# Transformer trunk with mixed attention and gated convolutional feed-forward layers

A Trainium2 kernel in Tile, and a series of changes to it. Each change is traced through the code, then its result is given.

Each layer runs a mixer (attention items interleaved with dense projections, then gates, branch products and `w_o`) and then a feed-forward part with a three-tap convolution, GELU and a gated product. The dense products use operands split into `hi` and `lo` F32R tiles, accumulate three matmul terms in PSUM banks, and are drained by the scalar and vector engines. In `ffn`, units 0 and 1 are plain; every later `up(j)` replaces the eight block products by seven, using sums of weight blocks and the sums of activation blocks `S[1]` to `S[4]`. Generators set the order in which the code is traced: `chain` advances the following unit once at the start of a pass and once at each `"turn"`, and `drive` interleaves two streams. Tile derives all semaphores and hands out the tagged slots: `wh` and `wl` four each, `wr` and `ql` two each, `bias` and `ot` one each, and two PSUM banks per tag.

## The inputs

The reference program's inputs, by name, type and shape:

~~~text
x: float32 [1, 1024, 1024]
norm1: float32 [2, 1024]
w_in: float32 [2, 1024, 5120]
b_gate: float32 [2, 2048]
w_br: float32 [2, 512, 1024]
w_o: float32 [2, 1024, 1024]
norm2: float32 [2, 1024]
w_up: float32 [2, 1024, 5632]
conv_w: float32 [2, 3, 2816]
conv_b: float32 [2, 2816]
w_down: float32 [2, 2816, 1024]
norm_f: float32 [1024]
~~~

## The kernel

This version passes the check below. Parts that the changes do not touch are left out, as marked.

~~~python
import concourse.bass as bass
import concourse.tile as tile
from concourse import mybir
from concourse._compat import with_exitstack
from concourse.masks import make_identity
F32 = mybir.dt.float32
F32R = mybir.dt.float32r
I32 = mybir.dt.int32
BF16 = mybir.dt.bfloat16
AF = mybir.ActivationFunctionType
ALU = mybir.AluOpType
PSUM = bass.MemoryType.PSUM
DRAM = bass.MemoryType.DRAM
P = 128
T = 1024
D = 1024
KD = D // P
HF = 512
DFF = 2816
NF = DFF // P
W_A = 768
OFF_QA, OFF_KA, OFF_VA = 0, W_A, 2 * W_A
OFF_QB, OFF_KB, OFF_VB = 2304, 2560, 2816
OFF_G = 3072
SCALE = 0.125
FAR = 1e30
SLOPES = [2.0 ** (-8.0 * h / 12) for h in range(1, 13)]
EPS = 1e-6
GRP = 2
NRAW = 2
PT = 5
WARM = 6
RATE = (0.7, 0.85, 1.0, 0.9)
AHEAD = 200
def f32(ap):
    return ap.bitcast(F32)
@with_exitstack
def trunk_kernel(ctx, tc, x, norm1, w_in, b_gate, w_br, w_o, norm2, w_up, conv_w, conv_b, w_down, norm_f, out, depth=None, probe=None):
# ... lines 39 to 42 left out
    cp = ctx.enter_context(tc.tile_pool(name="cp", bufs=1))
    sb = ctx.enter_context(tc.tile_pool(name="sb", bufs=1))
    ps = ctx.enter_context(tc.tile_pool(name="ps", bufs=2, space=PSUM))
    dr = ctx.enter_context(tc.tile_pool(name="dr", bufs=1, space=DRAM))
    ident = cp.tile([P, P], F32, name="ident")
    make_identity(nc, ident)
    ones = cp.tile([P, 1], F32, name="ones")
    pool.memset(ones, 1.0)
    eps = cp.tile([P, 1], F32, name="eps")
    pool.memset(eps, EPS)
    zero = cp.tile([P, 1], F32, name="zero")
    pool.memset(zero, 0.0)
    mask_b = cp.tile([P, P], BF16, name="mask_b")
    base0 = cp.tile([P, 256], BF16, name="base0")
    base2 = cp.tile([P, 256], BF16, name="base2")
    def masks():
        t = [sb.tile([P, 256], F32, tag="pt", bufs=PT, name=f"msk{i}") for i in range(3)]
# ... lines 60 to 66 left out
        rem = sb.tile([P, 256], I32, tag="pt", bufs=PT, name="rem")
# ... lines 68 to 72 left out
    g1 = cp.tile([P, 1, KD], F32, name="g1")
    g2 = cp.tile([P, 1, KD], F32, name="g2")
    bg = cp.tile([P, 1, 16], F32, name="bg")
    cw = cp.tile([P, 3, NF], F32, name="cw")
    cb = cp.tile([P, 1, NF], F32, name="cb")
    def columns(dst, src, raw):
        rows = src.shape[0] * (src.shape[1] // P)
        nc.sync.dma_start(raw[:rows, :], src.rearrange("a (c p) -> (a c) p", p=P))
        yield
        pt = ps.tile([P, 512], F32, tag="t", name="pt_c")
        pe.transpose(pt[:, :rows], raw[:rows, :], ident[:rows, :rows])
        dve.tensor_copy(dst.rearrange("p a c -> p (a c)"), pt[:, :rows])
    xs = [dr.tile([P, KD, HF], F32, name=f"xs{n}") for n in range(2)]
    gs = dr.tile([KD, 2, P, 2, HF], F32, name="gs")
    dn = [dr.tile([4, T], F32, name=f"dn{i}") for i in range(2)]
    df = [dr.tile([4, T], F32, name=f"df{i}") for i in range(2)]
    def bank(tag, name):
        return ps.tile([P, 512], F32, tag=tag, name=name)
    def small(name, dtype=F32):
        return sb.tile([P, 512], dtype, tag="pt", bufs=PT, name=name)
    def big(name, dtype=F32):
        return sb.tile([P, 2, T], dtype, tag="e8", bufs=6, name=name)
    def split(hi, lo, src):
        act.copy(hi, src)
        dve.tensor_tensor(lo, src, f32(hi), ALU.subtract)
    def weights(src, cols):
        per = 512 // cols
        got = []
        src = src.rearrange("(k p) n -> p k n", p=P)
        for r in range(0, KD, per):
            raw = sb.tile([P, per, cols], F32, tag="wr", bufs=NRAW, name="w_raw")
            nc.sync.dma_start(raw, src[:, r : r + per, :])
            hi = sb.tile([P, per, cols], F32R, tag="wh", bufs=4, name="w_hi")
            lo = sb.tile([P, per, cols], F32R, tag="wl", bufs=4, name="w_lo")
            split(hi, lo, raw)
            got += [(hi[:, i, :], lo[:, i, :]) for i in range(per)]
        return got
    def product(o, pairs, first=True, last=True):
        n = len(pairs)
        quantum = 2 * 512 // o.shape[-1]
        for i, ((lh, ll), (rh, rl)) in enumerate(pairs):
            pe.matmul(o, lh, rh, start=(first and i == 0), stop=False)
            pe.matmul(o, lh, rl, start=False, stop=False)
            pe.matmul(o, ll, rh, start=False, stop=(last and i == n - 1))
            if i % quantum == quantum - 1 and i < n - 1:
                yield
    def drive(side, main, ratio, lead=0):
        due = 0.0
        for _ in range(lead):
            next(main, 0)
        for _ in side:
            due += ratio
            while due >= 1.0:
                due -= 1.0
                if next(main, 0) == 0:
                    due = -1e9
        for _ in main:
            pass
    def relay(*units, primed=False):
        if not primed:
            next(units[0])
        for i, u in enumerate(units):
            if i + 1 < len(units):
                next(units[i + 1])
            yield from u
    class Dense:
        def __init__(self):
            self.main, self.fill, self.done = [], [], set()
            self.now = self.nxt = None
            self.due = 0.0
        def choose(self):
            if self.main and self.main[0][1] <= self.done:
                name, _, gen = self.main.pop(0)
            elif self.fill:
                name, gen = None, self.fill.pop(0)
            else:
                return None
            next(gen)
            return name, gen
        def step(self):
            while True:
                if self.now is None:
                    self.now = self.nxt or self.choose()
                    if self.now is None:
                        return False
                    self.nxt = self.choose()
                if next(self.now[1], 0) != 0:
                    return True
                self.done.add(self.now[0])
                self.now = None
        def advance(self, rate):
            self.due += rate
            while self.due >= 1.0:
                self.due -= 1.0
                if not self.step():
                    self.due = 0.0
        def until(self, names):
            while not set(names) <= self.done:
                assert self.step(), (names, self.done)
        def finish(self):
            while self.step():
                pass
# ... lines 175 to 194 left out
            def late(f=micro[-1][1], name=name):
                f()
                dense.done.add(name)
            nxt, nmicro = [], None
            pending = items[i + 1] if i + 1 < len(items) else None
            def begin():
                nonlocal pending, nxt, nmicro
                if pending and set(pending[1]) <= dense.done:
                    nxt, nmicro = pending[4]()
                    pending = None
# ... lines 205 to 230 left out
    H = [[None, None], [None, None]]
    def h_part(n, k):
        return H[n][0][:, k, :], H[n][1][:, k, :]
    def new_h(n):
        H[n] = [
            sb.tile([P, KD, HF], F32R, tag=f"hh{n}", name=f"hh{n}"),
            sb.tile([P, KD, HF], F32R, tag=f"hl{n}", name=f"hl{n}"),
        ]
    X = [None, None]
    def new_x(n):
        X[n] = sb.tile([P, KD, HF], F32, tag=f"x{n}", name=f"x{n}")
    ACC = [None, None]
    def norm_add(n, e):
        if e == 0:
            ACC[n] = sb.tile([P, 2, HF], F32, tag="ql", bufs=2, name="nrm")
        acc, sq = ACC[n][:, 0, :], ACC[n][:, 1, :]
        act.activation(sq if e else acc, X[n][:, e, :], AF.Square)
        if e:
            pool.tensor_tensor(acc, acc, sq, ALU.add)
    def norm(n, gain):
        acc = ACC[n][:, 0, :]
        ss = sb.tile([P, 8], F32, tag="ss", bufs=2, name="ss")
# ... lines 253 to 273 left out
    R = {}
    def values(key, l, off, tag, tiled):
        w = weights(w_in[l][:, off : off + 256], 256)
        yield
        vt = R[key] = sb.tile([P, 8, 4, P], F32R, tag=tag, name="v_" + tag)
# ... lines 279 to 296 left out
    def view(t, tiled, n):
        if tiled:
            return t.rearrange("p (r n j) -> p n r j", r=4, n=2)[:, n, :, :]
        return t[:, n * HF : (n + 1) * HF]
    def grid(o, tiled):
        return o.rearrange("p (j r) -> p r j", r=4) if tiled else o
    def keys_half(kt, w, n, tiled):
        o = bank("ps", "k_ps")
        yield from product(o, [(w[k], h_part(n, k)) for k in range(KD)])
        og = grid(o, tiled)
        ka, kb = view(kt[:, 0, :], tiled, n), view(kt[:, 1, :], tiled, n)
        act.copy(ka[0:64], og[0:64])
        act.copy(kb[64:128], og[64:128])
        dve.tensor_tensor(ka[64:128], og[0:64], f32(ka[0:64]), ALU.subtract)
        dve.tensor_tensor(kb[0:64], og[64:128], f32(kb[64:128]), ALU.subtract)
        yield
    def queries_half(q, w, n, tiled, scale):
        qt, ql = q
        o = bank("ps", "q_ps")
        yield from product(o, [(w[k], h_part(n, k)) for k in range(KD)])
        og = grid(o, tiled)
        qa, qb, qv = (view(a, tiled, n) for a in (qt[:, 0, :], qt[:, 1, :], ql))
        for q2, src in ((qa, og[0:64]), (qb, og[64:128])):
            act.mul(q2[0:64], src, scale)
            act.mul(q2[64:128], src, scale)
        dve.scalar_tensor_tensor(qv[0:64], og[0:64], scale, f32(qa[0:64]), ALU.mult, ALU.subtract)
        dve.scalar_tensor_tensor(qv[64:128], og[64:128], scale, f32(qb[64:128]), ALU.mult, ALU.subtract)
        yield
    def keys(key, l, off, tiled):
        w = weights(w_in[l][:, off : off + P], P)
        yield
        kt = R[key] = big("kt", F32R)
        for n in range(2):
            yield from keys_half(kt, w, n, tiled)
    def queries(key, l, off, tiled, scale):
        w = weights(w_in[l][:, off : off + P], P)
        yield
        q = R[key] = (big("qt", F32R), sb.tile([P, T], F32R, tag="ql", bufs=2, name="ql"))
        for n in range(2):
            yield from queries_half(q, w, n, tiled, scale)
    def keys_queries(kk, kq, l, offk, offq, scale):
        wk = weights(w_in[l][:, offk : offk + P], P)
        wq = weights(w_in[l][:, offq : offq + P], P)
        yield
        kt = R[kk] = big("kt", F32R)
        q = R[kq] = (big("qt", F32R), sb.tile([P, T], F32R, tag="ql", bufs=2, name="ql"))
        for n in range(2):
            yield from keys_half(kt, wk, n, False)
            yield from queries_half(q, wq, n, False, scale)
    def scores(o, s, q, k, qs, ks):
        qt, ql = q
        r = slice(64 * s, 64 * s + 64)
        pe.matmul(o, qt[:, s, qs], k[:, s, ks], start=True, stop=False, skip_group_check=True)
        pe.matmul(o, ql[r, qs], k[r, s, ks], start=False, stop=True, skip_group_check=True)
    def parts(src, n, name):
        hi, lo = small(name + "h", F32R), small(name + "l", F32R)
        with tc.high_priority(offset=AHEAD):
            split(hi[:, :n], lo[:, :n], src[:, :n])
        return hi, lo
    def fold(dst, o):
        n = o.shape[-1]
        tmp = small("fold")
        with tc.high_priority(offset=AHEAD):
            act.copy(tmp[0:64, :n], o[64:128, :])
            dve.tensor_tensor(dst, o[0:64, :], tmp[0:64, :n], ALU.add)
    def stick_item(pr, s, qp):
# ... lines 363 to 367 left out
        def score(a):
            i = 2 * qp + a
            L = P * (i + 1)
            bt = rows[a] = sb.tile([P, T], F32, tag="p4", bufs=4, name="beta")
# ... lines 372 to 385 left out
        def blocks(kb):
            return [(j, a) for j in range(2) for a in range(2) if kb + j <= 2 * qp + a]
        def turn(kb):
            tp = bank("t", "sb_t")
            todo = blocks(kb)
            for c, (j, a) in enumerate(todo):
                pe.transpose(tp[:, c * P : c * P + P], rows[a][:, (kb + j) * P : (kb + j + 1) * P], ident)
            shared[kb] = parts(tp, len(todo) * P, "sb")
# ... lines 394 to 413 left out
    def near_item(pr, s):
        if s == 0:
            R["st0", pr] = sb.tile([P, 2, 2, 8], F32, tag="st0", bufs=2, name="st0")
# ... lines 417 to 421 left out
        def score(m):
            if m == 0:
                shared["bias"] = sb.tile([P, 512], F32, tag="bias", name="bias0")
                dve.tensor_scalar(shared["bias"][:, 0:256], base0, SLOPES[slot], None, ALU.mult)
            if m % 2 == 0:
                got[m // 2] = sb.tile([P, T], F32, tag="p4", bufs=4, name="p0")
# ... lines 428 to 435 left out
            for b, c, zz in todo:
# ... lines 437 to 439 left out
                act.activation(pp, pp, AF.Exp, bias=nm, scale=-1.0, accum_out=st[:, 1, s, b : b + 1])
        def turn(i, some):
            tp = bank("t", "t0")
            w = 0
            for kb, bs in some:
                for b in bs:
                    col = 256 * (b % 4) + (P if b == kb else 0)
                    pe.transpose(tp[:, w * P : (w + 1) * P], got[b // 4][:, col : col + P], ident)
                    w += 1
            shared[i] = parts(tp, w * P, "p0")
        def apply(i, some, n, first, last):
# ... lines 451 to 466 left out
            if last:
                fold(on[64 * s : 64 * s + 64, pr, n * HF : (n + 1) * HF], o)
                if s == 1 and n == 1:
                    tp = bank("t", "st0_t")
                    pe.transpose(tp[0:32, 0:P], st.rearrange("p a s b -> p (a s b)"), ident)
                    row = sb.tile([32, P], F32, tag="pt", bufs=PT, name="st0_r")
# ... lines 473 to 489 left out
    def tok_view(d):
        return d.rearrange("c (n j r) -> j c n r", n=2, r=4)
    def far_item(pr, s, r, share):
        slot = 2 * pr + s
        qk = [(R["q1", pr], R["k1", pr]), (R["q2", pr], R["k2", pr])]
        if s == 0 and r == 0:
            R["st1", pr] = sb.tile([P, 2, 2, 2, 4], F32, tag="st1", bufs=2, name="st1")
# ... lines 497 to 499 left out
        def score():
            if r == 0:
                bias = share["bias"] = sb.tile([P, 2, 256], F32, tag="bias", name="bias1")
# ... lines 503 to 505 left out
            pt = shared["p"] = sb.tile([P, T], F32, tag="p4", bufs=4, name="p1")
# ... lines 507 to 511 left out
            for n in range(2):
# ... lines 513 to 519 left out
                act.activation(flat, flat, AF.Exp, bias=nm, scale=-1.0, accum_out=st[:, 1, s, n, r : r + 1])
        def turn(g):
            pt = shared["p"]
            tp = bank("t", "t1")
            pe.transpose(tp[:, 0:P], pt[:, P * g : P * g + P], ident)
            pe.transpose(tp[:, P : 2 * P], pt[:, 256 + 256 * g : 384 + 256 * g], ident)
            pe.transpose(tp[:, 2 * P : 3 * P], pt[:, 384 + 256 * g : 512 + 256 * g], ident)
            shared[g] = parts(tp, 384, "p1")
        def apply(g):
# ... lines 529 to 531 left out
            for p in (0, 1):
                pe.matmul(o[:, oc : oc + 256], vt[:, r, slot, :], shared[g][p][:, 0:256], start=(r % 2 == 0 and g == 0 and p == 0), stop=False, skip_group_check=True)
            for p in (0, 1):
                pe.matmul(o[:, oc + P : oc + 256], vt[:, 4 + r, slot, :], shared[g][p][:, 256:384], start=False, stop=(r % 2 == 1 and g == 1 and p == 1), skip_group_check=True)
            if r % 2 == 1 and g == 1:
                if R["ot", pr] is None:
                    R["ot", pr] = sb.tile([P, T], F32, tag="ot", name="ot")
                fold(R["ot", pr][64 * s : 64 * s + 64, 512 * (r // 2) : 512 * (r // 2) + 512], o)
                if s == 1 and r == 3:
                    join(pr)
        return [score], [(lambda g=g: turn(g), lambda g=g: apply(g)) for g in range(2)]
    def join(pr):
        st, on, ot = R["st1", pr], R["on"], R["ot", pr]
        sn = sb.tile([P, 2, 2, 2, 4], F32, tag="sn", bufs=1, name="sn")
        nc.sync.dma_start(sn.rearrange("j a s n r -> j (a s) n r"), tok_view(dn[pr]))
        nat, far_ = (t.rearrange("j a s n r -> j a (s n r)") for t in (sn, st))
        w = sb.tile([P, 6, 16], F32, tag="sw", bufs=1, name="sw")
        f = sb.tile([P, 2, 16], F32, tag="sf", bufs=1, name="sf")
        dve.tensor_tensor(w[:, 0, :], nat[:, 0, :], far_[:, 0, :], ALU.min)
        dve.tensor_tensor(w[:, 1, :], w[:, 0, :], nat[:, 0, :], ALU.subtract)
        dve.tensor_tensor(w[:, 2, :], w[:, 0, :], far_[:, 0, :], ALU.subtract)
        act.activation(w[:, 1:3, :], w[:, 1:3, :], AF.Exp)
        dve.tensor_tensor(w[:, 3, :], w[:, 1, :], nat[:, 1, :], ALU.mult)
        dve.tensor_tensor(w[:, 4, :], w[:, 2, :], far_[:, 1, :], ALU.mult)
        dve.tensor_tensor(w[:, 3, :], w[:, 3, :], w[:, 4, :], ALU.add)
        dve.reciprocal(w[:, 5, :], w[:, 3, :])
        dve.tensor_tensor(f[:, 0, :], w[:, 1, :], w[:, 5, :], ALU.mult)
        dve.tensor_tensor(f[:, 1, :], w[:, 2, :], w[:, 5, :], ALU.mult)
        nc.sync.dma_start(tok_view(df[pr]), f.rearrange("j a (s n r) -> j (a s) n r", s=2, n=2))
        fn = sb.tile([P, T], F32, tag="p4", bufs=4, name="fn")
        ft = sb.tile([P, T], F32, tag="p4", bufs=4, name="ft")
        for a, t in enumerate((fn, ft)):
            for s in range(2):
                nc.sync.dma_start(t[64 * s : 64 * s + 64, :], df[pr][2 * a + s, :].partition_broadcast(64))
        dve.tensor_tensor(on[:, pr, :], on[:, pr, :], fn, ALU.mult)
        for n in range(2):
            src = ot.rearrange("p (r n j) -> p n j r", r=4, n=2)[:, n]
            fv = ft.rearrange("p (n j r) -> p n j r", n=2, r=4)[:, n]
            dve.tensor_tensor(fv, src, fv, ALU.mult)
        dve.tensor_tensor(on[:, pr, :], on[:, pr, :], ft, ALU.add)
    def gate(l, c):
        ab, e = c % 2, c // 2
        cc = ab * KD + e
        w = weights(w_in[l][:, OFF_G + cc * P : OFF_G + (cc + 1) * P], P)
        yield
        for n in range(2):
            o = bank("ps", "g_ps")
            yield from product(o, [(w[k], h_part(n, k)) for k in range(KD)])
            t = small("gt")
            act.activation(t, o, AF.Identity, bias=bg[:, 0, cc : cc + 1])
            nc.sync.dma_start(gs[e, n, :, ab, :], t)
            yield
    def wo_chunk(l, n, e):
        w = weights(w_o[l][:, e * P : (e + 1) * P], P)
        yield
        o = bank("ps", "o_ps")
        yield from product(o, [(w[k], h_part(n, k)) for k in range(KD)])
        dve.tensor_tensor(X[n][:, e, :], X[n][:, e, :], o, ALU.add)
        norm_add(n, e)
        yield
    def residual_in():
        for n in range(2):
            for c in range(4):
                xr = sb.tile([P, T], F32, tag="ql", bufs=2, name="xr")
                t0 = n * HF + c * P
                nc.sync.dma_start(xr, xin[t0 : t0 + P, :])
                for e0 in (0, 4):
                    yield
                    tp = bank("ps", "x_t")
                    for e in range(4):
                        pe.transpose(tp[:, e * P : (e + 1) * P], xr[:, (e0 + e) * P : (e0 + e + 1) * P], ident)
                    act.copy(X[n][:, e0 : e0 + 4, c * P : (c + 1) * P], tp.rearrange("p (e t) -> p e t", e=4))
    def mixer(l, pending):
# ... lines 605 to 607 left out
        vectors = setup(l)
        next(vectors)
        if l == 0:
            head = relay(values("vb", l, OFF_VB, "x0", False), keys_queries(("kb", 0), ("qb", 0), l, OFF_KB, OFF_QB, SCALE))
        else:
            head = relay(keys_queries(("kb", 0), ("qb", 0), l, OFF_KB, OFF_QB, SCALE), values("vb", l, OFF_VB, "x0", False))
        drive(pending, head, 2.0 if l == 0 else 0.7, 0 if l == 0 else 2)
        for _ in vectors:
            pass
        dense = Dense()
        dense.fill = [gate(l, c) for c in range(16)]
        def kq(name, pr, after, off, tiled, scale):
            offk, offq = (OFF_KB, OFF_QB) if name == "b" else (OFF_KA, OFF_QA)
            return [
                (None, after, keys(("k" + name, pr), l, offk + off, tiled)),
                (name + str(pr), after, queries(("q" + name, pr), l, offq + off, tiled, scale)),
            ]
# ... lines 625 to 637 left out
        for pr in range(2):
            for i in range(8):
                needs = ["b1"] if pr else []
                items.append((f"B{pr}{i}", needs, [], RATE[0], lambda pr=pr, i=i: stick_item(pr, i // 4, i % 4)))
        for pr in range(2):
            for s in range(2):
                items.append((f"N{pr}{s}", [f"0{pr}"], ["v0"], RATE[1], lambda pr=pr, s=s: near_item(pr, s)))
        for pr in range(2):
            share = {}
            for i in range(8):
                if i % 4 == 0:
                    share = {}
                items.append((f"T{pr}{i}", [f"1{pr}", f"2{pr}"], ["v1", "v2"], RATE[2 + pr], lambda pr=pr, i=i, share=share: far_item(pr, i // 4, i % 4, share)))
        attend(dense, items)
        dense.finish()
# ... lines 653 to 667 left out
        def gate_in(i):
            if i < len(todo):
                n, e = todo[i]
                gt = gts[i] = sb.tile([P, 2, HF], F32, tag="p4", bufs=4, name="gin")
                nc.sync.dma_start(gt, gs[e, n])
                act.activation(gt, gt, AF.Sigmoid)
        def branch_in(i):
            if i < len(todo):
                e, wb = todo[i][1], big("br_w", F32R)
                for q in range(2):
                    raw = sb.tile([P, 2, 256], F32, tag="wr", bufs=NRAW, name="br_raw")
                    nc.sync.dma_start(raw, w_br[l].rearrange("(k p) n -> p k n", p=P)[:, 2 * q : 2 * q + 2, e * P : (e + 2) * P])
                    split(*(wb[:, h, 512 * q : 512 * q + 512].rearrange("p (k n) -> p k n", k=2) for h in range(2)), raw)
                wbs.append([[wb[:, h, 512 * q : 512 * q + 512].rearrange("p (k n) -> p k n", k=2) for h in range(2)] for q in range(2)])
        def merged(n, e, m):
            split(H[n][0][:, e, :], H[n][1][:, e, :], m)
        residual = residual_in() if l == 0 else iter(())
        wo = [wo_chunk(l, n, e) for n in range(2) for e in range(KD)]
        next(wo[0])
        next(residual, None)
        branch_in(0)
        for i in range(3):
            gate_in(i)
        for i, (n, e) in enumerate(todo):
            sl = slice(n * HF, (n + 1) * HF)
            if e == 0:
                new_h(n)
# ... lines 695 to 697 left out
            gt = gts.pop(i)
            ec = slice((e % 2) * P, (e % 2 + 1) * P)
            for ab, nm in enumerate("ab"):
                o = bank("st"[ab], "br_ps")
                (wh, wl), (xh, xl) = wb[ab], oh[nm]
                for _ in product(o, [((wh[:, c, ec], wl[:, c, ec]), (xh[:, c, sl], xl[:, c, sl])) for c in range(2)]):
                    pass
                with tc.high_priority(offset=AHEAD):
                    dve.tensor_tensor(gt[:, ab, :], gt[:, ab, :], o, ALU.mult)
            m = small("mrg")
            pool.tensor_tensor(m, gt[:, 0, :], gt[:, 1, :], ALU.add)
            late.append((n, e, m))
            if len(late) > 1:
                merged(*late.pop(0))
            gate_in(i + 3)
            next(residual, None)
        merged(*late.pop(0))
        for _ in residual:
            pass
        drive(norm(0, g2[:, 0, :]), relay(*wo, primed=True), 2.5, 36)
        return norm(1, g2[:, 0, :])
    def ffn(l, pending, final):
        G, W, S = {}, {}, {}
        def conv(j, n, o, halo):
            tap = [cw[:, i, j : j + 1] for i in range(3)]
            c = small("cv")
            act.activation(c, o, AF.Identity, bias=cb[:, 0, j : j + 1], scale=tap[2])
            dve.scalar_tensor_tensor(c[:, 1:], o[:, 0 : HF - 1], tap[1], c[:, 1:], ALU.mult, ALU.add)
            dve.scalar_tensor_tensor(c[:, 2:], o[:, 0 : HF - 2], tap[0], c[:, 2:], ALU.mult, ALU.add)
            if n == 0:
                dve.tensor_copy(halo, o[:, HF - 2 : HF])
            else:
                dve.scalar_tensor_tensor(c[:, 0:1], halo[:, 1:2], tap[1], c[:, 0:1], ALU.mult, ALU.add)
                dve.scalar_tensor_tensor(c[:, 0:2], halo, tap[0], c[:, 0:2], ALU.mult, ALU.add)
            act.activation(c, c, AF.Gelu)
            return c
        def gated(j, n, c, v):
            dve.tensor_tensor(c, c, v, ALU.mult)
            sl = slice(n * HF, (n + 1) * HF)
            split(G[j][0][:, sl], G[j][1][:, sl], c)
        def begin(j):
            if j < NF - 2:
                G[j] = [sb.tile([P, T], F32R, tag="p4", bufs=4, name="g") for _ in range(2)]
            else:
                both = big("g", F32R)
                G[j] = [both[:, i, :] for i in range(2)]
        def chain(units):
            for _ in range(3):
                next(units[0])
            for i, u in enumerate(units):
                then = units[i + 1] if i + 1 < len(units) else iter(())
                next(then, None)
                for word in u:
                    if word == "turn":
                        next(then, None)
                    else:
                        yield
        def part(j, vv, n, w, cs, halo):
            o = bank("s" if vv else "ps", "u_ps")
            yield from product(o, [(w[k], h_part(n, k)) for k in range(KD)])
            if vv == 0:
                cs[n] = conv(j, n, o, halo)
            else:
                gated(j, n, cs[n], o)
            yield
        def up_weights(j, vv):
            return weights(w_up[l][:, vv * DFF + j * P : vv * DFF + (j + 1) * P], P)
        def up_plain(j, order, extra):
            yield
            yield
            w = [up_weights(j, 0), up_weights(j, 1)]
            yield
            yield "turn"
            yield "turn"
            begin(j)
            halo, cs = sb.tile([P, 2], F32, tag="halo", bufs=2, name="halo"), {}
            for i, (vv, n) in enumerate(order):
                also = extra.get(i, iter(()))
                for _ in part(j, vv, n, w[vv], cs, halo):
                    next(also, None)
                    yield
                for _ in also:
                    pass
        def half(n, k):
            return [(H[n][0][:, 4 * k + i, :], H[n][1][:, 4 * k + i, :]) for i in range(4)]
        def whole(dst, parts_):
            pool.tensor_tensor(dst, f32(parts_[0]), f32(parts_[1]), ALU.add)
        def sums_1():
            for t in (3, 1, 2):
                hi, lo = big("t_hi", F32R), big("t_lo", F32R)
                S[t] = [tuple(x.rearrange("p a (b c) -> p (a b) c", c=HF)[:, i, :] for x in (hi, lo)) for i in range(4)]
            for i in range(4):
                p = sb.tile([P, 2, HF], F32, tag="ot", name="t_p")
                b11, b12, b22 = p[:, 0, :], p[:, 1, :], small("t_q")
                whole(b22, half(1, 1)[i])
                whole(b12, half(1, 0)[i])
                dve.tensor_tensor(b22, b22, b12, ALU.subtract)
                split(*S[3][i], b22)
                yield
                whole(b11, half(0, 0)[i])
                dve.tensor_tensor(b12, b12, b11, ALU.subtract)
                split(*S[1][i], b12)
                yield
                dve.tensor_tensor(b11, b22, b11, ALU.add)
                split(*S[2][i], b11)
                yield
        def sums_2():
            S[4] = half(1, 0)
            for i in range(4):
                p = sb.tile([P, 2, HF], F32, tag="ot", name="t_p")
                b21, t2 = p[:, 0, :], p[:, 1, :]
                whole(b21, half(0, 1)[i])
                whole(t2, S[2][i])
                dve.tensor_tensor(b21, b21, t2, ALU.subtract)
                split(*S[4][i], b21)
                yield
        def piece(src):
            hi = sb.tile([P, 512], F32R, tag="wh", bufs=4, name="w_hi")
            lo = sb.tile([P, 512], F32R, tag="wl", bufs=4, name="w_lo")
            split(hi, lo, src)
            return hi, lo
        def seven(o, w, b, first, last):
            for i, (rh, rl) in enumerate(b):
                c = slice(i * P, (i + 1) * P)
                pe.matmul(o, w[0][:, c], rh, start=(first and i == 0), stop=False, skip_group_check=True)
                pe.matmul(o, w[0][:, c], rl, start=False, stop=False, skip_group_check=True)
                pe.matmul(o, w[1][:, c], rh, start=False, stop=(last and i == 3), skip_group_check=True)
                if i == 1:
                    yield
        def up(j):
            def src(vv):
                return w_up[l][:, vv * DFF + j * P : vv * DFF + (j + 1) * P].rearrange("(k p) n -> p k n", p=P)
            ra = sb.tile([P, 2, 512], F32, tag="ql", bufs=2, name="up_a")
            nc.sync.dma_start(ra.rearrange("p a (k n) -> p (a k) n", n=P), src(0))
            rv = []
            for h in range(2):
                rv.append(sb.tile([P, 512], F32, tag="wr", bufs=NRAW, name="up_v"))
                nc.sync.dma_start(rv[h].rearrange("p (k n) -> p k n", n=P), src(1)[:, 4 * h : 4 * h + 4, :])
            a11, a12, a21, a22 = ra[:, 0, :], ra[:, 1, :], rv[0], rv[1]
            yield
            s3 = sb.tile([P, 512], F32, tag="bias", name="up_s")
            pool.tensor_tensor(s3, a11, a21, ALU.subtract)
            pool.tensor_tensor(a21, a21, a22, ALU.add)
            yield
            w1 = piece(a11)
            pool.tensor_tensor(a11, a21, a11, ALU.subtract)
            w6 = piece(a11)
            yield
            begin(j)
            halo = sb.tile([P, 2], F32, tag="halo", bufs=2, name="halo")
            c11, b1 = bank("ps", "u_c11"), bank("s", "u_p6")
            yield from seven(c11, w1, half(0, 0), True, True)
            u2 = small("u2")
            act.copy(u2, c11)
            w5 = piece(a21)
            yield
            yield from seven(b1, w6, S[2], True, True)
            dve.tensor_tensor(u2, u2, b1, ALU.add)
            w7 = piece(s3)
            yield "turn"
            yield
            b2, b3 = bank("ps", "u_c12"), bank("s", "u_c21")
            yield from seven(b2, w5, S[1], True, True)
            w2 = piece(a12)
            yield
            yield from seven(b3, w7, S[3], True, True)
            c22 = small("c22")
            dve.tensor_tensor(c22, u2, b3, ALU.add)
            dve.tensor_tensor(c22, c22, b2, ALU.add)
            pool.tensor_tensor(a12, a12, a11, ALU.subtract)
            w3 = piece(a12)
            yield
            yield from seven(c11, w2, half(0, 1), False, True)
            ca = conv(j, 0, c11, halo)
            w4 = piece(a22)
            yield "turn"
            yield
            yield from seven(b2, w3, half(1, 1), False, True)
            c12 = small("c12")
            dve.tensor_tensor(c12, u2, b2, ALU.add)
            cc = conv(j, 1, c12, halo)
            yield
            yield from seven(b3, w4, S[4], False, True)
            dve.tensor_tensor(u2, u2, b3, ALU.add)
            gated(j, 0, ca, u2)
            gated(j, 1, cc, c22)
            yield
        def wdown(j):
            both = big("wd", F32R)
            hi, lo = both[:, 0, :], both[:, 1, :]
            for c in (slice(0, 512), slice(512, 1024)):
                raw = sb.tile([P, 512], F32, tag="wr", bufs=NRAW, name="wd_raw")
                nc.sync.dma_start(raw, w_down[l][j * P : (j + 1) * P, c])
                split(hi[:, c], lo[:, c], raw)
            W[j] = [[x[:, h * 512 : (h + 1) * 512] for x in (hi, lo)] for h in range(2)]
        def down(js, n, e, sub=slice(0, HF)):
            ec = slice((e % 4) * P, (e % 4 + 1) * P)
            sl = slice(n * HF + sub.start, n * HF + sub.stop)
            o = bank("t" if e % 2 else "o", "d_ps")[:, : sub.stop - sub.start]
            pairs = []
            for j in js:
                wh, wl = W[j][e // 4]
                pairs.append(((wh[:, ec], wl[:, ec]), (G[j][0][:, sl], G[j][1][:, sl])))
            for _ in product(o, pairs):
                pass
            dve.tensor_tensor(X[n][:, e, sub], X[n][:, e, sub], o, ALU.add)
        def down_all(js):
            def load(c):
                raw = R["wd"] = sb.tile([P, 2, 512], F32, tag="ot", name="wd_raw")
                nc.sync.dma_start(raw, w_down[l][js[0] * P : (js[0] + 2) * P, c * 512 : (c + 1) * 512].rearrange("(j p) n -> p j n", p=P))
            def pieces(c):
                for i, j in enumerate(js):
                    W.setdefault(j, {})[c] = piece(R["wd"][:, i, :])
            load(0)
            yield
            yield
            pieces(0)
            yield
            load(1)
            pieces(1)
            yield "turn"
            yield "turn"
            for c in range(2):
                for n in range(2):
                    for e in range(4 * c, 4 * c + 4):
                        down(js, n, e)
                        yield
        units = [
            up_plain(0, [(0, 0), (1, 0), (0, 1), (1, 1)], {}),
            up_plain(1, [(0, 0), (0, 1), (1, 1), (1, 0)], {0: (one := sums_1()), 1: one, 3: sums_2()}),
        ]
        for j in range(2, NF):
            units.append(up(j))
            if j % 2 == 0 and j < NF - 2:
                units.append(down_all([j - 2, j - 1]))
        drive(pending, chain(units), 0.7, 2)
        last = list(range(NF - 4, NF))
        for j in last:
            wdown(j)
        return final(down, last)
    def enter(l):
        def go(down, js):
            for e in range(KD):
                down(js, 0, e)
                norm_add(0, e)
            nc.sync.dma_start(xs[0], X[0])
            def second():
                for e in range(KD):
                    down(js, 1, e)
                    norm_add(1, e)
                    yield
            drive(norm(0, g1[:, 0, :]), second(), 0.7, 2)
            nc.sync.dma_start(xs[1], X[1])
            return norm(1, g1[:, 0, :])
        return go
    def leave(down, js):
        gf = sb.tile([P, D], F32, tag="ot", name="gf")
        nc.sync.dma_start(gf, norm_f.partition_broadcast(P))
        def quarter(u):
            for e in range(KD):
                down(js, u // 2, e, slice(256 * (u % 2), 256 * (u % 2) + 256))
                yield
        def store(u):
            for c in range(2):
                n, t0 = u // 2, 256 * (u % 2) + c * P
                ss = sb.tile([P, 8], F32, tag="ss", bufs=2, name="ss")
                y = sb.tile([P, 2, HF], F32, tag="ql", bufs=2, name="y")
                tps = []
                for d2 in range(2):
                    tp = bank("s" if c else "ps", "y_t")
                    for d in range(4):
                        pe.transpose(tp[:, d * P : (d + 1) * P], X[n][:, 4 * d2 + d, t0 : t0 + P], ident)
                    act.activation(y[:, d2, :], tp, AF.Square, accum_out=ss[:, d2 : d2 + 1])
                    tps.append(tp)
                    yield
                dve.tensor_tensor(ss[:, 2:3], ss[:, 0:1], ss[:, 1:2], ALU.add)
                act.activation(ss[:, 3:4], ss[:, 2:3], AF.Sqrt, bias=eps[:, 0:1], scale=1.0 / D)
                dve.reciprocal(ss[:, 4:5], ss[:, 3:4])
                for d2 in range(2):
                    dve.scalar_tensor_tensor(y[:, d2, :], tps[d2], ss[:, 4:5], gf[:, d2 * HF : (d2 + 1) * HF], ALU.mult, ALU.mult)
                nc.sync.dma_start(yout[n * HF + t0 : n * HF + t0 + P, :], y.rearrange("p a b -> p (a b)"))
        for _ in quarter(0):
            pass
        for u in range(1, 4):
            g = quarter(u)
            next(g)
            next(g)
            drive(store(u - 1), g, 1.0)
        for _ in store(3):
            pass
    def first():
        gb = sb.tile([P, T], F32, tag="ot", name="gb")
        warm = sb.tile([P, 8], F32, tag="ss", bufs=2, name="warm")
        act.activation(warm[:, 0:1], eps, AF.Sqrt)
        wp = bank("t", "warm")
        for _ in range(WARM):
            pe.matmul(wp[:, 0:P], ident, ident, start=True, stop=True)
        for n in range(2):
            new_h(n)
            for c in range(4):
                t0 = n * HF + c * P
                xr = sb.tile([P, T], F32, tag="p4", bufs=4, name="xr")
# ... lines 1000 to 1002 left out
                sq = sb.tile([P, T], F32, tag="ql", bufs=2, name="xsq")
                ss = sb.tile([P, 8], F32, tag="ss", bufs=2, name="ss")
# ... lines 1005 to 1036 left out
_INS = ["x", "norm1", "w_in", "b_gate", "w_br", "w_o", "norm2", "w_up", "conv_w", "conv_b", "w_down", "norm_f"]
def kernel(**inputs):
# ... lines 1039 to 1043 left out
    for name in _INS:
        a = np.ascontiguousarray(inputs[name])
        arrays[f"in_{name}_dram"] = a
        args.append(nc.dram_tensor(f"in_{name}_dram", a.shape, mybir.dt.from_np(a.dtype), kind="ExternalInput").ap())
    args.append(nc.dram_tensor("out_0_dram", (1, T, D), F32, kind="ExternalOutput").ap())
# ... lines 1049 to 1053 left out
~~~

## The check

Each version is built for the chip and then run in the instruction-level simulator with its race detector on. The run must end, and the outputs must be finite and agree with the reference within bounds. A version can fail by a data race (a PSUM bank conflict among them), a semaphore race, a deadlock, NaN or inf, wrong values, a read of memory that it has not written, or a refusal by the build. The simulator fills memory that was never written with NaN and refuses most reads of bytes that still belong to an earlier tile. Tile gives a tile its slot at its first write; tiles of one tag take their slots in the order in which the code first writes them, while other ready work may be reordered; a deadlock over slots is found when the kernel is built.

## Change 1, to the kernel above

~~~diff
--- before.py
+++ after.py
@@ -741,17 +741,6 @@
             else:
                 both = big("g", F32R)
                 G[j] = [both[:, i, :] for i in range(2)]
-        def chain(units):
-            for _ in range(3):
-                next(units[0])
-            for i, u in enumerate(units):
-                then = units[i + 1] if i + 1 < len(units) else iter(())
-                next(then, None)
-                for word in u:
-                    if word == "turn":
-                        next(then, None)
-                    else:
-                        yield
         def part(j, vv, n, w, cs, halo):
             o = bank("s" if vv else "ps", "u_ps")
             yield from product(o, [(w[k], h_part(n, k)) for k in range(KD)])
@@ -763,12 +752,8 @@
         def up_weights(j, vv):
             return weights(w_up[l][:, vv * DFF + j * P : vv * DFF + (j + 1) * P], P)
         def up_plain(j, order, extra):
-            yield
-            yield
             w = [up_weights(j, 0), up_weights(j, 1)]
             yield
-            yield "turn"
-            yield "turn"
             begin(j)
             halo, cs = sb.tile([P, 2], F32, tag="halo", bufs=2, name="halo"), {}
             for i, (vv, n) in enumerate(order):
@@ -834,12 +819,10 @@
                 rv.append(sb.tile([P, 512], F32, tag="wr", bufs=NRAW, name="up_v"))
                 nc.sync.dma_start(rv[h].rearrange("p (k n) -> p k n", n=P), src(1)[:, 4 * h : 4 * h + 4, :])
             a11, a12, a21, a22 = ra[:, 0, :], ra[:, 1, :], rv[0], rv[1]
-            yield
+            w1 = piece(a11)
             s3 = sb.tile([P, 512], F32, tag="bias", name="up_s")
             pool.tensor_tensor(s3, a11, a21, ALU.subtract)
             pool.tensor_tensor(a21, a21, a22, ALU.add)
-            yield
-            w1 = piece(a11)
             pool.tensor_tensor(a11, a21, a11, ALU.subtract)
             w6 = piece(a11)
             yield
@@ -854,7 +837,6 @@
             yield from seven(b1, w6, S[2], True, True)
             dve.tensor_tensor(u2, u2, b1, ALU.add)
             w7 = piece(s3)
-            yield "turn"
             yield
             b2, b3 = bank("ps", "u_c12"), bank("s", "u_c21")
             yield from seven(b2, w5, S[1], True, True)
@@ -870,7 +852,6 @@
             yield from seven(c11, w2, half(0, 1), False, True)
             ca = conv(j, 0, c11, halo)
             w4 = piece(a22)
-            yield "turn"
             yield
             yield from seven(b2, w3, half(1, 1), False, True)
             c12 = small("c12")
@@ -903,21 +884,15 @@
             dve.tensor_tensor(X[n][:, e, sub], X[n][:, e, sub], o, ALU.add)
         def down_all(js):
             def load(c):
-                raw = R["wd"] = sb.tile([P, 2, 512], F32, tag="ot", name="wd_raw")
+                raw = sb.tile([P, 2, 512], F32, tag="ot", name="wd_raw")
                 nc.sync.dma_start(raw, w_down[l][js[0] * P : (js[0] + 2) * P, c * 512 : (c + 1) * 512].rearrange("(j p) n -> p j n", p=P))
-            def pieces(c):
                 for i, j in enumerate(js):
-                    W.setdefault(j, {})[c] = piece(R["wd"][:, i, :])
+                    W.setdefault(j, {})[c] = piece(raw[:, i, :])
             load(0)
             yield
-            yield
-            pieces(0)
-            yield
-            load(1)
-            pieces(1)
-            yield "turn"
-            yield "turn"
             for c in range(2):
+                if c == 0:
+                    load(1)
                 for n in range(2):
                     for e in range(4 * c, 4 * c + 4):
                         down(js, n, e)
@@ -930,7 +905,7 @@
             units.append(up(j))
             if j % 2 == 0 and j < NF - 2:
                 units.append(down_all([j - 2, j - 1]))
-        drive(pending, chain(units), 0.7, 2)
+        drive(pending, relay(*units), 0.7, 2)
         last = list(range(NF - 4, NF))
         for j in last:
             wdown(j)
~~~

The change replaces `chain` with `relay`, drops the "turn" yields, and gathers each unit's loads, `s3`, `w1` and `w6` (or first `w_down` pieces) into one opening step. Two things are to be checked: whether `w6` of the next `up` can take its `wh` slot before the current unit's `w5` to `w4` free `wr`, and whether `load(1)` in `down_all` finds `wh` slots.

`relay` calls `next(units[i + 1])` once, before `yield from u`. For the first adjacent pair of seven-product units, `up(3)` and `up(4)`, the whole opening of `up(4)` is therefore traced ahead of `w5` of `up(3)`. The `wh` order is `w1`, `w6` of `up(4)`, then `w5`, `w7`, `w2`, `w3`, `w4` of `up(3)`.

That `w6` reads `a11` rewritten from `a21`, so it needs both `up_v` tiles of `up(4)`. `wr` has `NRAW = 2` slots, and `up(3)` holds both: `rv[0]` until `w5`, `rv[1]` until `w4`. The first `up_v` of `up(4)` waits for `w5`; `w5` stands behind `w6` in `wh`; `w6` waits for that `up_v`. The circle is closed, even with a free `wh` slot. `s3` adds a second circle, since `bias` is held until `w7`, but `s3` reads `a21` and so meets `wr` first.

In `down_all([0, 1])`, the two pieces of `load(1)` take slots freed by the eight `c == 0` downs, which read `load(0)` and not `load(1)`; that place holds. The build deadlocks at `wr`.

Verdict: it deadlocks.

Result: the version deadlocked.

~~~text
DeadlockException: Deadlock detected!
Tile up_a_7950 (needed by I-7951, InstDMACopy from kernel.py::816) is waiting for a slot of tag 'ql' of pool 'sb' (bufs=2); all of that tag's slots are held by up_a_7486, up_a_7642.
Tile up_v_7644 (needed by I-7645, InstDMACopy from kernel.py::820) is waiting for a slot of tag 'wr' of pool 'sb' (bufs=2); all of that tag's slots are held by up_v_7488, up_v_7490.
Tile wd_raw_7968 (needed by I-7969, InstDMACopy from kernel.py::888) is waiting for a slot of tag 'ot' of pool 'sb' (bufs=1); all of that tag's slots are held by wd_raw_7800.
If the tiles on a line above must be live at the same time, raise bufs= for their tag or give some of them another tag.
  line 1024, in kernel: with tile.TileContext(nc) as tc:
~~~

## Change 2, to the kernel above

~~~diff
--- before.py
+++ after.py
@@ -870,7 +870,6 @@
             yield from seven(c11, w2, half(0, 1), False, True)
             ca = conv(j, 0, c11, halo)
             w4 = piece(a22)
-            yield "turn"
             yield
             yield from seven(b2, w3, half(1, 1), False, True)
             c12 = small("c12")
~~~

The change removes the second "turn" from `up`, so the unit after an `up` is advanced twice rather than three times before its own pass begins. Two things are to be checked: whether `w1` and `w6` are still written before `seven` reads them and in a `wh` order that the slots allow, and whether `R["wd"]` still holds `load(0)` when `pieces(0)` runs in `down_all`.

`chain` calls `next(then, None)` when an `up` pass starts and again at the `"turn"` after `w7 = piece(s3)`. By then a following `up` has issued its loads, `s3` and the rewrite of `a21`. Its own pass opens with `w1 = piece(a11)`, the rewrite of `a11` and `w6 = piece(a11)`, all ahead of the `yield` before `begin(j)` and `seven(c11, w1, ...)`. The `wh` order is one unit's seven tiles, `w1`, `w6`, `w5`, `w7`, `w2`, `w3`, `w4`, and then the next unit's. Four slots take the first four. `w2`, `w3` and `w4` reuse those of `w1`, `w6` and `w5`, whose `seven` calls are traced earlier. So every piece is written before its reader, and its slot comes free.

A following `down_all` has run `load(0)` and one empty step. Its pass first advances the next `up`, which touches only `ql` and `wr`, and then runs `pieces(0)`. `R["wd"]` is assigned only in `load`, and `load(1)` comes after `pieces(0)`; an `up` separates any two `down_all` units. `R["wd"]` still names the first tile, which keeps the one `ot` slot.

Verdict: it passes the check.

Result: the version passed the check.

## Change 3, to the kernel above

~~~diff
--- before.py
+++ after.py
@@ -736,11 +736,7 @@
             sl = slice(n * HF, (n + 1) * HF)
             split(G[j][0][:, sl], G[j][1][:, sl], c)
         def begin(j):
-            if j < NF - 2:
-                G[j] = [sb.tile([P, T], F32R, tag="p4", bufs=4, name="g") for _ in range(2)]
-            else:
-                both = big("g", F32R)
-                G[j] = [both[:, i, :] for i in range(2)]
+            G[j] = [sb.tile([P, T], F32R, tag="p4", bufs=4, name="g") for _ in range(2)]
         def chain(units):
             for _ in range(3):
                 next(units[0])
@@ -780,21 +776,21 @@
                     pass
         def half(n, k):
             return [(H[n][0][:, 4 * k + i, :], H[n][1][:, 4 * k + i, :]) for i in range(4)]
-        def whole(dst, parts_):
-            pool.tensor_tensor(dst, f32(parts_[0]), f32(parts_[1]), ALU.add)
         def sums_1():
             for t in (3, 1, 2):
                 hi, lo = big("t_hi", F32R), big("t_lo", F32R)
                 S[t] = [tuple(x.rearrange("p a (b c) -> p (a b) c", c=HF)[:, i, :] for x in (hi, lo)) for i in range(4)]
             for i in range(4):
-                p = sb.tile([P, 2, HF], F32, tag="ot", name="t_p")
-                b11, b12, b22 = p[:, 0, :], p[:, 1, :], small("t_q")
-                whole(b22, half(1, 1)[i])
-                whole(b12, half(1, 0)[i])
-                dve.tensor_tensor(b22, b22, b12, ALU.subtract)
-                split(*S[3][i], b22)
+                if i % 2 == 0:
+                    b11s = sb.tile([P, 2, HF], F32, tag="ot", name="t_11")
+                b12, t3 = bank("t", "t_12"), bank("o", "t_3")
+                b22, b11 = sb.tile([P, HF], F32, tag="bias", name="t_22"), b11s[:, i % 2, :]
+                pool.tensor_tensor(b22, *(f32(x) for x in half(1, 1)[i]), ALU.add)
+                pool.tensor_tensor(b11, *(f32(x) for x in half(0, 0)[i]), ALU.add)
+                dve.tensor_tensor(b12, *(f32(x) for x in half(1, 0)[i]), ALU.add)
+                dve.tensor_tensor(t3, b22, b12, ALU.subtract)
+                split(*S[3][i], t3)
                 yield
-                whole(b11, half(0, 0)[i])
                 dve.tensor_tensor(b12, b12, b11, ALU.subtract)
                 split(*S[1][i], b12)
                 yield
@@ -804,12 +800,11 @@
         def sums_2():
             S[4] = half(1, 0)
             for i in range(4):
-                p = sb.tile([P, 2, HF], F32, tag="ot", name="t_p")
-                b21, t2 = p[:, 0, :], p[:, 1, :]
-                whole(b21, half(0, 1)[i])
-                whole(t2, S[2][i])
-                dve.tensor_tensor(b21, b21, t2, ALU.subtract)
-                split(*S[4][i], b21)
+                t = sb.tile([P, HF], F32, tag="bias", name="t_21")
+                pool.tensor_tensor(t, *(f32(x) for x in half(0, 1)[i]), ALU.add)
+                for x in S[2][i]:
+                    dve.tensor_tensor(t, t, f32(x), ALU.subtract)
+                split(*S[4][i], t)
                 yield
         def piece(src):
             hi = sb.tile([P, 512], F32R, tag="wh", bufs=4, name="w_hi")
@@ -882,14 +877,6 @@
             gated(j, 0, ca, u2)
             gated(j, 1, cc, c22)
             yield
-        def wdown(j):
-            both = big("wd", F32R)
-            hi, lo = both[:, 0, :], both[:, 1, :]
-            for c in (slice(0, 512), slice(512, 1024)):
-                raw = sb.tile([P, 512], F32, tag="wr", bufs=NRAW, name="wd_raw")
-                nc.sync.dma_start(raw, w_down[l][j * P : (j + 1) * P, c])
-                split(hi[:, c], lo[:, c], raw)
-            W[j] = [[x[:, h * 512 : (h + 1) * 512] for x in (hi, lo)] for h in range(2)]
         def down(js, n, e, sub=slice(0, HF)):
             ec = slice((e % 4) * P, (e % 4 + 1) * P)
             sl = slice(n * HF + sub.start, n * HF + sub.stop)
@@ -901,39 +888,41 @@
             for _ in product(o, pairs):
                 pass
             dve.tensor_tensor(X[n][:, e, sub], X[n][:, e, sub], o, ALU.add)
-        def down_all(js):
+        def down_weights(js):
             def load(c):
-                raw = R["wd"] = sb.tile([P, 2, 512], F32, tag="ot", name="wd_raw")
+                raw = sb.tile([P, 2, 512], F32, tag="ot", name="wd_raw")
                 nc.sync.dma_start(raw, w_down[l][js[0] * P : (js[0] + 2) * P, c * 512 : (c + 1) * 512].rearrange("(j p) n -> p j n", p=P))
-            def pieces(c):
+                return raw
+            def pieces(raw, c):
                 for i, j in enumerate(js):
-                    W.setdefault(j, {})[c] = piece(R["wd"][:, i, :])
-            load(0)
-            yield
-            yield
-            pieces(0)
-            yield
-            load(1)
-            pieces(1)
+                    W.setdefault(j, {})[c] = piece(raw[:, i, :])
+            raw = load(0)
+            yield
+            yield
+            pieces(raw, 0)
+            yield
+            pieces(load(1), 1)
+        def down_all(js, halves=(0, 1)):
+            yield from down_weights(js)
             yield "turn"
             yield "turn"
             for c in range(2):
-                for n in range(2):
+                for n in halves:
                     for e in range(4 * c, 4 * c + 4):
                         down(js, n, e)
                         yield
         units = [
             up_plain(0, [(0, 0), (1, 0), (0, 1), (1, 1)], {}),
             up_plain(1, [(0, 0), (0, 1), (1, 1), (1, 0)], {0: (one := sums_1()), 1: one, 3: sums_2()}),
+            down_all([0, 1], (1, 0)),
         ]
         for j in range(2, NF):
             units.append(up(j))
-            if j % 2 == 0 and j < NF - 2:
+            if j % 2 == 0 and j > 2:
                 units.append(down_all([j - 2, j - 1]))
+        last = [NF - 2, NF - 1]
+        units.append(down_weights(last))
         drive(pending, chain(units), 0.7, 2)
-        last = list(range(NF - 4, NF))
-        for j in last:
-            wdown(j)
         return final(down, last)
     def enter(l):
         def go(down, js):
~~~

The change keeps every `G` in `p4`, moves scratch of `sums_1` and `sums_2` to `bias` and PSUM banks, drops `wdown`, and reorders the down units. Two things are to be checked: whether `b22` holds the difference that `S[2]` needs when it is added to `b11`, and whether the `p4`, `ot` and `wh` slots free in the order that the new `units` list needs.

In the kernel above, `dve.tensor_tensor(b22, b22, b12, ALU.subtract)` overwrites `b22`, so the later add to `b11` uses the difference. The changed code sends that difference to `t3` with `dve.tensor_tensor(t3, b22, b12, ALU.subtract)`, while `dve.tensor_tensor(b11, b22, b11, ALU.add)` stays as it was. Here `b22` is written only by the pool add over `half(1, 1)[i]`. `S[2][i]` becomes b22 + b11, where the seven products need b22 - b12 + b11.

`seven(b1, w6, S[2])` then adds (a21 + a22 - a11)·b12 to `u2`, which enters `c12`, `c22` and the last `u2`. `sums_2` subtracts the same `S[2]`, so `S[4]` is off by -b12; through `w4` this cancels only the a22 term of the last `u2`. Only `c11` is right.

The slots do free. `down_all([0, 1], (1, 0))` reads `G[0]` and `G[1]` before `up(2)` needs `p4`, and later downs never need the `G[j]` that waits for them. The first `wd_raw` leaves `ot` once the plain products, which read no `S`, free `wh`. The kernel therefore builds and its outputs are wrong.

Verdict: it gives wrong values.

Result: the version gave wrong values.

~~~text
output 0 (1, 1024, 1024): relative error 8.579e-01 (under 2e-2 is asked for); farthest at (0, 551, 167): -2.292698621749878 for 2.5419509410858154
~~~

## Change 4, to the kernel above

~~~diff
--- before.py
+++ after.py
@@ -804,12 +804,11 @@
         def sums_2():
             S[4] = half(1, 0)
             for i in range(4):
-                p = sb.tile([P, 2, HF], F32, tag="ot", name="t_p")
-                b21, t2 = p[:, 0, :], p[:, 1, :]
-                whole(b21, half(0, 1)[i])
-                whole(t2, S[2][i])
-                dve.tensor_tensor(b21, b21, t2, ALU.subtract)
-                split(*S[4][i], b21)
+                t = sb.tile([P, HF], F32, tag="bias", name="t_21")
+                pool.tensor_tensor(t, *(f32(x) for x in half(0, 1)[i]), ALU.add)
+                for x in S[2][i]:
+                    dve.tensor_tensor(t, t, f32(x), ALU.subtract)
+                split(*S[4][i], t)
                 yield
         def piece(src):
             hi = sb.tile([P, 512], F32R, tag="wh", bufs=4, name="w_hi")
~~~

The change makes `sums_2` use one `bias` tile per step in place of two halves of an `ot` tile, subtracting the two parts of `S[2]` in turn. Two things are to be checked: whether `t_21` can get the `bias` slot that `s3` of the following `up` holds until `w7`, and whether every read of `half(1, 0)` precedes the writes to `S[4]`.

`up_plain(1)` yields both `"turn"`s before its four parts, so `s3` of `up(2)` takes the one `bias` slot ahead of `t_21`; `sums_2` is the extra of index 3. The last read of `s3` is `w7 = piece(s3)`. In `wh` order, `w1`, `w6`, `w5`, `w7` of `up(2)` follow the four weight tiles of `up_plain(1)`, so they fit the four slots which those free, and none of them waits for a `seven`. The freeing products read `h_part` and write `ps` and `s` banks; neither they nor the pool operations on `a21` and `a11` need `t_21`. `w7` can therefore run, `s3` is released, and the four `t_21` tiles follow in turn, each released after its `split`.

`S[4]` is `half(1, 0)`, the first four chunks of `H[1]`. The parts with n = 1 stand at indices 1 and 2 of `up_plain(1)`, and `up_plain(0)` is traced before it. `sums_1` is drained at index 0 by `for _ in also:`. All those reads are traced before the `split` at index 3, so Tile makes the writes wait. Later units read the block only as `S[4]`.

Verdict: it passes the check.

Result: the version passed the check.

## Change 5, to the kernel above

~~~diff
--- before.py
+++ after.py
@@ -592,7 +592,7 @@
     def residual_in():
         for n in range(2):
             for c in range(4):
-                xr = sb.tile([P, T], F32, tag="ql", bufs=2, name="xr")
+                xr = sb.tile([P, T], F32, tag="ot", name="xr")
                 t0 = n * HF + c * P
                 nc.sync.dma_start(xr, xin[t0 : t0 + P, :])
                 for e0 in (0, 4):
~~~

The change moves the `xr` tile of `residual_in` from the two-slot tag `ql` to the one-slot tag `ot`. Two things are to be checked: whether the last reads of `R["ot", pr]` in `join` are free to finish before the first `xr` load takes that slot, and whether each later `xr` load waits only on transposes that can run without it.

`join` reads `ot` only in `dve.tensor_tensor(fv, src, fv, ALU.mult)`, once for each n. `ft` there comes from `df[pr]`, which comes from `f`, `w`, `sn` and `st`; no line of `join` reads `xr` or `X`. `fn` and `ft` take `p4` slots, and the `gin` tiles come later in that tag. `attend(dense, items)` stands before `residual_in()`, so both reads are traced ahead of the first `xr` load and can finish without it. That load then takes the one `ot` slot. The slot is large enough, because `ot` and `xr` are both `[P, T]` in `F32`.

There are eight `xr` tiles, two n by four c. Each is read by eight transposes, four per `e0`, and `residual_in` traces all eight before the next `sb.tile`. Their inputs are `xr` and `ident`. Their `x_t` banks come from the two of tag `ps`, and each is released by the `act.copy` into `X[n]`; the branch products of the same loop use tags `s` and `t`. A later load thus waits only for transposes that never need it, and the eight loads pass through one slot in turn.

Verdict: it passes the check.

Result: the version passed the check.

## Change 6, to the kernel above

~~~diff
--- before.py
+++ after.py
@@ -787,18 +787,20 @@
                 hi, lo = big("t_hi", F32R), big("t_lo", F32R)
                 S[t] = [tuple(x.rearrange("p a (b c) -> p (a b) c", c=HF)[:, i, :] for x in (hi, lo)) for i in range(4)]
             for i in range(4):
-                p = sb.tile([P, 2, HF], F32, tag="ot", name="t_p")
-                b11, b12, b22 = p[:, 0, :], p[:, 1, :], small("t_q")
-                whole(b22, half(1, 1)[i])
-                whole(b12, half(1, 0)[i])
-                dve.tensor_tensor(b22, b22, b12, ALU.subtract)
-                split(*S[3][i], b22)
+                if i % 2 == 0:
+                    b11s = sb.tile([P, 2, HF], F32, tag="ot", name="t_11")
+                b12, t3 = bank("t", "t_12"), bank("o", "t_3")
+                b22, b11 = sb.tile([P, HF], F32, tag="bias", name="t_22"), b11s[:, i % 2, :]
+                pool.tensor_tensor(b22, *(f32(x) for x in half(1, 1)[i]), ALU.add)
+                pool.tensor_tensor(b11, *(f32(x) for x in half(0, 0)[i]), ALU.add)
+                dve.tensor_tensor(b12, *(f32(x) for x in half(1, 0)[i]), ALU.add)
+                dve.tensor_tensor(t3, b22, b12, ALU.subtract)
+                split(*S[3][i], t3)
                 yield
-                whole(b11, half(0, 0)[i])
                 dve.tensor_tensor(b12, b12, b11, ALU.subtract)
                 split(*S[1][i], b12)
                 yield
-                dve.tensor_tensor(b11, b22, b11, ALU.add)
+                dve.tensor_tensor(b11, t3, b11, ALU.add)
                 split(*S[2][i], b11)
                 yield
         def sums_2():
~~~

The change rebuilds the scratch of `sums_1`: `b22` moves to `bias`, `b12` and the new `t3` to PSUM banks `t` and `o`, and one `ot` tile serves two steps. Two things are to be checked: whether `t_22` can get the `bias` slot that `s3` of the following `up` holds until `w7`, and whether each instruction's engine and inputs suit its PSUM operands.

Both `"turn"`s of `up_plain(1)` precede its parts, so `s3` of `up(2)` takes the one `bias` slot before any `t_22`, and `w7 = piece(s3)` is its last reader. `w1`, `w6`, `w5`, `w7` follow the four weight tiles of `up_plain(1)` in `wh` and fit the four slots those free, with no `seven` needed in between. The products that free them use banks `ps` and `s`, while `sums_1` now uses `t` and `o` and no `pt` tile, so no `cv` queues behind it. `w7` runs, `s3` leaves, and each `t_22` is released after the subtraction into `t3`.

The Trainium skill's page "PSUM — Partial Sum Buffer" bars GpSimd from PSUM and allows a VectorE instruction one tensor input from it. The pool adds write `b22` and `b11` in SBUF from `H`. `b12` is written from two SBUF inputs; `t3`, the update of `b12` and the last add each read one PSUM tensor, as does the vector half of `split` on `t3` and on `b12`. A `[P, 512]` F32 bank is 2 KiB. `b11` receives `t3 + b11`, so `S[2]` keeps its value.

Verdict: it passes the check.

Result: the version passed the check.
